# A change to a kernel

A Trainium2 kernel in Tile. Each change is traced through the code before it is run; then its result is given, and at the end why.

## The inputs

From the reference program:

~~~python
D_MODEL = 1024
BATCH = 1
SEQ = 512
DEPTH = 2
HEAD_DIM = 64
N_Q_HEADS = 8
N_KV_HEADS = 2
GQA_GROUP = N_Q_HEADS // N_KV_HEADS
WINDOW = 128
ROPE_THETA = 10000.0
RET_HEADS = 4
RET_QK_DIM = 128
RET_V_DIM = 2 * RET_QK_DIM
RET_CHUNK = 128
RET_THETA = 10000.0
D_FF = 4 * D_MODEL
EPS = 1e-6
ATT_Q = N_Q_HEADS * HEAD_DIM
ATT_KV = N_KV_HEADS * HEAD_DIM
RET_QK = RET_HEADS * RET_QK_DIM
RET_V = RET_HEADS * RET_V_DIM
SPLIT_SIZES = (ATT_Q, ATT_KV, ATT_KV, RET_QK, RET_QK, RET_V, RET_V, D_MODEL, D_MODEL)
W_IN = sum(SPLIT_SIZES)
SPLIT_POINTS = tuple(int(v) for v in np.cumsum(SPLIT_SIZES)[:-1])
GRID_W = 64
CTX_LEN = 256
D_MIX = D_MODEL
D_MLSTM = D_MIX // 2
D_NA = D_MIX - D_MLSTM
H_MLSTM = D_MLSTM // HEAD_DIM
H_NA = D_NA // HEAD_DIM
N_GATE = 4 * H_MLSTM
D_IN = 4 * D_MLSTM + 3 * D_NA + N_GATE
MLSTM_CHUNK = 64
NA_ROWS_MAX = 8
NA_COLS = 16
D_FF_2 = 4 * D_MODEL
N_MOD = 6
ROPE_BASE = 10000.0
F_BIAS_LO = 3.0
F_BIAS_HI = 6.0
_drawn_inputs = setup_inputs
def setup_inputs(seed=0):
    out = dict(first_inputs(seed))
    for name, value in second_inputs(seed + 1).items():
        if name != "x":
            out[name + "_2"] = value
    return out
def setup_inputs(seed=0):
    import zlib
    import numpy as np
    out = dict(_drawn_inputs(seed))
    spreads = {}
    factors = {'sinks': 6.938,
     'norm1_g_2': 5.777,
     'mlstm_norm_g_2': 8.0,
     'rpb_2': 8.0,
     'norm2_g_2': 4.381,
     'final_g_2': 2.844}
    for name, (base, spread) in spreads.items():
        noise = np.random.default_rng([zlib.crc32(name.encode()), seed]).standard_normal(out[name].shape)
        drawn = base * np.exp(spread * noise) if base else spread * noise
        out[name] = jnp.asarray(drawn.astype(out[name].dtype))
    for name, factor in factors.items():
        out[name] = (out[name] * factor).astype(out[name].dtype)
    return out
~~~

## The kernel

This version passes the check below. Parts that the changes do not touch are left out, as marked.

~~~python
import itertools
import numpy as np
import concourse.bass as bass
from concourse import mybir
F32 = mybir.dt.float32
F32R = mybir.dt.float32r
AF = mybir.ActivationFunctionType
ALU = mybir.AluOpType
AX = mybir.AxisListType
PSUM = bass.MemoryType.PSUM
NEG = -1.0e30
EPS = 1e-6
T = 512
D = 1024
KT = 8
# ... lines 16 to 26 left out
    rope = np.stack([np.cos(ang), np.sin(ang) * sgn[:, None]], 1)
# ... lines 28 to 55 left out
    for pr in range(4):
# ... lines 57 to 75 left out
def woven(main, nmain, side, nside):
    j = 0
    for i, _ in enumerate(main):
        while side is not None and j * nmain < (i + 1) * nside:
            j += 1
            if next(side, StopIteration) is StopIteration:
                side = None
        yield
    if side is not None:
        yield from side
def weave(main, nmain, side, nside):
    run(woven(main, nmain, side, nside))
def run(*gens):
    for g in gens:
        for _ in g:
            pass
def mesh(*parts):
    order = sorted(((i + 0.5) / n, k) for k, (_, n) in enumerate(parts) for i in range(n))
    for _, k in order:
        next(parts[k][0], None)
def staged(n, *stages):
    for i in range(n + len(stages) - 1):
        for d in reversed(range(len(stages))):
            if 0 <= i - d < n:
                stages[d](i - d)
        yield
def chain(*gens):
    for g in gens:
        yield from g
class Net:
# ... lines 106 to 108 left out
        self.A = A
# ... lines 110 to 112 left out
    def mark(self, label):
        if self.marks is not None:
            self.marks.append((self.nc.next_id(), label))
# ... lines 116 to 122 left out
    def t(self, pool, shape, dt=F32, tag=None, bufs=None):
        tag = tag or self.nm("t")
        kw = {} if bufs is None else {"bufs": bufs}
        return pool.tile(shape, dt, name=self.nm(tag), tag=tag, **kw)
    def u(self, n=T, dt=F32):
        return self.t(self.up, [128, T], dt, "u")[:, :n]
    def ps(self, tag):
        return self.t(self.pp[tag], [128, 512], F32, tag)
# ... lines 131 to 143 left out
    def split(self, src, n=T, into=None):
        nc = self.nc
        hi, lo = into or self.pair(n)
        nc.scalar.activation(hi, src, AF.Copy)
        nc.vector.tensor_tensor(lo, src, hi.bitcast(F32), op=ALU.subtract)
        return hi, lo
    def scaled_split(self, src, g):
        nc = self.nc
        hi, lo = self.pair(T)
        nc.scalar.activation(hi, src, AF.Copy, scale=g)
        nc.vector.scalar_tensor_tensor(lo, src, g, hi.bitcast(F32), op0=ALU.mult, op1=ALU.subtract)
        return hi, lo
    def w_load(self, ap, kt, cols):
        st = self.t(self.wp, [128, 2048], F32, "wst", 2)
# ... lines 158 to 162 left out
        hi = self.t(self.wp, [128, 1024], F32R, "whi", 3)
        lo = self.t(self.wp, [128, 1024], F32R, "wlo", 3)
# ... lines 165 to 170 left out
        C = ap.shape[1]
        per = 2048 // (kt * 128)
        for c0 in range(0, C, per * 128):
# ... lines 174 to 178 left out
        mm = self.nc.tensor.matmul
        mm(out=ps, lhsT=wh, rhs=xh, start=first, stop=False)
        mm(out=ps, lhsT=wh, rhs=xl, start=False, stop=False)
        mm(out=ps, lhsT=wl, rhs=xh, start=False, stop=last)
    def gemm_t(self, w, xs, n, kt, order=None):
        wh, wl = w
        ps = self.ps("g")[:, :n]
        order = list(order or range(kt))
# ... lines 187 to 189 left out
    def products(self, ap, xs, n, kt, sink, order=None):
        for i, w in enumerate(self.w_tiles(ap, kt)):
            sink(i, self.gemm_t(w, xs, n, kt, order))
            yield
    def tok_products(self, ap, xs, nb, evac):
        cols = ap.shape[1]
        kper = 1024 // cols
        ws = []
        for k0 in range(0, KT, kper):
            v = self.w_load(ap[k0 * 128 : (k0 + kper) * 128, :], kper, cols)
            ws.append(self.w_split(v, kper, cols))
        mm = self.nc.tensor.matmul
# ... lines 202 to 212 left out
    def sq_acc(self, acc, src, first, n=T):
# ... lines 214 to 231 left out
    def tok_sums(self, ps, accs, nb):
        mm = self.nc.tensor.matmul
        for b in range(nb):
            for i, a in enumerate(accs):
                mm(out=ps[:, b : b + 1], lhsT=a[:, b * 128 : (b + 1) * 128], rhs=self.ones[:, 0:1],
                   start=i == 0, stop=i == len(accs) - 1)
# ... lines 238 to 244 left out
        nb = n // 128
        ps = self.ps("t")
# ... lines 247 to 249 left out
        src = col
# ... lines 251 to 255 left out
        row = self.u(n)
# ... lines 257 to 273 left out
        src = self.packed(n)
        xs = []
# ... lines 276 to 290 left out
    def rotate(self, ps, cos, sin, kind, scale=1.0):
        nc = self.nc
        z, zs = self.u(), self.u()
        nc.scalar.activation(z, ps, AF.Copy, scale=scale)
        self.swap_dma(zs, z, kind)
        nc.vector.tensor_tensor(z, z, cos, op=ALU.mult)
        nc.gpsimd.tensor_tensor(zs, zs, sin, op=ALU.mult)
        nc.vector.tensor_tensor(z, z, zs, op=ALU.add)
        return z
# ... lines 300 to 302 left out
        src = z[p0 : p0 + 64]
        nc.scalar.activation(h2[0:64], src, AF.Copy)
        nc.scalar.activation(h2[64:128], src, AF.Copy)
        same = h2[p0 : p0 + 64].bitcast(F32)
# ... lines 307 to 309 left out
    def query_stack(self, z, p0, n, perm=None):
        nc = self.nc
        qs = self.u(n, F32R)
        o = 64 - p0
        src = z[p0 : p0 + 64]
        a, b = qs[p0 : p0 + 64], qs[o : o + 64]
        if perm is not None:
            src, a, b = perm(src, False), perm(a, True), perm(b, True)
        nc.scalar.activation(a, src, AF.Copy)
        nc.vector.tensor_tensor(b, src, a.bitcast(F32), op=ALU.subtract)
        return qs
    def consts(self):
        nc, A = self.nc, self.A
        cp = self.cp
        self.ident = self.t(cp, [128, 128])
        nc.sync.dma_start(out=self.ident, in_=A["c_id"])
        self.ones = self.t(cp, [128, 1])
        nc.gpsimd.memset(self.ones, 1.0)
    def attention(self, zq, zk, av, sink8, ao):
# ... lines 329 to 335 stand in the diff
            qs[p] = [self.query_stack(zq[p], 64 * j, T) for j in range(2)]
        def scores(i):
# ... lines 338 to 345 stand in the diff
            nb = 1 if b == 0 else 2
# ... lines 347 to 366 stand in the diff
            pt = self.ps("t")
            for c in range(nb):
                for j in range(2):
                    nc.tensor.transpose(pt[:, (2 * c + j) * 128 : (2 * c + j + 1) * 128],
                                        ss[:, j, c * 128 : (c + 1) * 128], self.ident)
            P = self.u()
            if i % 2 == 0:
                nc.scalar.activation(P[:, : 256 * nb], pt[:, : 256 * nb], AF.Copy)
            else:
                V.tensor_copy(P[:, : 256 * nb], pt[:, : 256 * nb])
# ... lines 377 to 401 stand in the diff
        for jb in range(4):
            n = T - 128 * jb
            ps = self.ps("s")
            js = slice(128 * jb, 128 * jb + 128)
# ... lines 406 to 410 left out
        rs, sq = [], []
        for e in range(2):
# ... lines 413 to 416 left out
            r, s = self.u(), self.u()
            nc.scalar.activation(r, ps, AF.Copy)
# ... lines 419 to 427 stand in the diff
        for e in range(2):
            nc.gpsimd.tensor_tensor(rs[e], rs[e], gt[e], op=ALU.mult)
# ... lines 430 to 439 left out
        nc.vector.tensor_tensor(z, ps, row, op=ALU.mult)
# ... lines 441 to 446 left out
        nc.vector.tensor_tensor(z, ps, row, op=ALU.mult)
        nc.scalar.activation(z, z, AF.Sigmoid)
        return z
    def mlp(self, w1, w2, xs, n, done, parts=4):
# ... lines 451 to 462 left out
        nc, A = self.nc, self.A
# ... lines 464 to 493 left out
        _, row = self.rms_end(acc)
# ... lines 495 to 502 left out
    def hybrid(self, l, acc, hs, gm, sink8):
        nc, A = self.nc, self.A
        w_in = A["w_in"][l]
        self.mark(f"z{l}")
        col, row = self.rms_end(acc)
# ... lines 508 to 514 left out
        av = self.t(self.bp, [128, 4, 128], F32, "av", 1)
# ... lines 516 to 518 left out
        def projections():
            for h in range(4):
                for o in (768, 1280):
                    yield from self.products(
                        w_in[:, o + 128 * h : o + 128 * h + 128], hs, T, KT,
                        lambda i, ps: qk.append(self.split(self.rotate(ps, rot[:, 2], rot[:, 3], 1))))
                v = self.t(self.bp, [128, 4, 256], F32, "rv", 4)
                vs.append(v)
                yield from self.tok_products(
                    w_in[:, 1792 + 256 * h : 2048 + 256 * h], hs, 4,
# ... lines 529 to 535 stand in the diff
            return self.products(w_in[:, 2816 + 256 * h : 3072 + 256 * h], hs, T, KT,
                                 lambda i, ps: gates.append(self.silu_gate(ps, row)))
# ... lines 538 to 548 left out
        mx = []
# ... lines 550 to 568 left out
        xs = self.get_x(self.xd)
        acc = self.u()
        hs = []
# ... lines 572 to 576 left out
        _, r2 = self.rms_end(acc, square=True)
# ... lines 578 to 606 left out
        nc, A = self.nc, self.A
        self.vc = self.t(self.cp, [128, 2, 128])
        rows = self.u()
# ... lines 610 to 613 left out
        for i, nm in enumerate(("norm1_g_2", "norm2_g_2")):
# ... lines 615 to 618 left out
        ps = self.ps("t")
# ... lines 620 to 628 left out
        self.mods = [self.t(self.cp, [128, 48, 2]) for _ in range(2)]
    def modulation(self, l):
        nc, A = self.nc, self.A
# ... lines 632 to 660 left out
    def modulate(self, xs, acc, mod, which, c, n, hs):
        nc = self.nc
        _, row = self.rms_end(acc, n=n)
        sh = lambda k: mod[:, 24 * which + k, c : c + 1]
        sc = lambda k: mod[:, 24 * which + 8 + k, c : c + 1]
        if n != T:
            h = self.t(self.hp, [128, KT, 2, n], F32R, "hc", 1)
        yield
        for k in range(KT):
            t = self.u(n)
            nc.scalar.activation(t, xs[k], AF.Copy, scale=sc(k))
            (nc.gpsimd if k % 2 else nc.vector).tensor_tensor(t, t, row, op=ALU.mult)
            hi, lo = self.pair(n) if n == T else (h[:, k, 0], h[:, k, 1])
            nc.scalar.activation(hi, t, AF.Identity, bias=sh(k))
            nc.vector.scalar_tensor_tensor(lo, t, sh(k), hi.bitcast(F32), op0=ALU.add, op1=ALU.subtract)
            hs.append((hi, lo))
            yield
    def gate_weights(self, w_in, l):
        nc, A = self.nc, self.A
        raw = self.u(256).rearrange("p (k c) -> p k c", k=KT)
        nc.sync.dma_start(out=raw, in_=w_in[:, 3584:3616].rearrange("(k p) c -> p k c", p=128))
        st = self.t(self.wp, [128, 2048], F32, "wst", 2)[:, :1024].rearrange("p (k c) -> p k c", k=KT)
# ... lines 683 to 685 left out
        bias = self.t(self.bp, [128, 1], F32, "gb", 2)
# ... lines 687 to 693 left out
        nch = n // 128
        V = nc.vector
        row = lambda: self.u(n)[0:64]
# ... lines 697 to 703 left out
        nc.scalar.activation(e, e, AF.Exp, scale=-1.0)
        s = row()
        V.tensor_scalar(s, e, 2.0, None, op0=ALU.add)
        V.reciprocal(s, s)
        V.tensor_tensor(s, s, e, op=ALU.mult)
        V.tensor_tensor(e, s, s, op=ALU.mult)
# ... lines 710 to 714 left out
        V.scalar_tensor_tensor(p, p, 1.0, s, op0=ALU.add, op1=ALU.mult)
        V.tensor_scalar(fz, fz, 0.0, None, op0=ALU.min)
# ... lines 717 to 726 left out
        V.tensor_tensor_scan(m[fw], fz[fw], ig[fw], i_fw, op0=ALU.add, op1=ALU.max)
        V.tensor_tensor_scan(m[bw, ::-1], fz[bw, ::-1], ig[bw, ::-1], i_bw, op0=ALU.add, op1=ALU.max)
        V.tensor_tensor_scan(b[fw], rst[fw], fz[fw], 0.0, op0=ALU.mult, op1=ALU.add)
# ... lines 730 to 732 left out
        V.tensor_tensor(a, b, m, op=ALU.subtract)
# ... lines 734 to 750 left out
        V.tensor_tensor(g(tmp), g(a), mb(0), op=ALU.add)
# ... lines 752 to 763 left out
        dr = self.t(self.dp, [2, 64, T])
# ... lines 765 to 768 left out
    def gate_cols(self, rows, n):
        nc = self.nc
        V = nc.vector
        nch = n // 128
        dr, mend, e1, e2, we = rows
        cols = self.t(self.bp, [128, 4, 4, 2, 8], F32, "gcols", 2)
# ... lines 775 to 787 left out
        wc = self.t(self.bp, [128, 8, 4], F32, "wc", 2)
        V.tensor_copy(wc[:, :, 0:nch], psw[:, 0 : 8 * nch].rearrange("p (i c) -> p i c", c=nch))
        return dr, cols, wc, mend
    def states(self, s, n, C, st):
        nc = self.nc
        V = nc.vector
        km, va = s["km"], s["va"]
        _, cols, wc, _ = s["gates"]
# ... lines 796 to 802 stand in the diff
                nc.tensor.transpose(ps[:, 128 * c : 128 * c + 128], km[p][:, 128 * c : 128 * c + 128], self.ident)
            kt[p] = self.u(n)
            nc.scalar.activation(kt[p], ps[:, :n], AF.Copy)
            hs = slice(2 * p, 2 * p + 2)
            vw[p] = [self.t(self.bp, [128, 4, 2, 65], F32, "vw", 3) for _ in range(2)]
            for d in range(2):
# ... lines 809 to 835 stand in the diff
        V = nc.vector
# ... lines 837 to 862 stand in the diff
                for h in range(2):
                    r = 32 * e + 2 * p + h
                    nc.sync.dma_start(out=wb[64 * h : 64 * h + 64], in_=dr[1, r : r + 1, :n].broadcast_to([64, n]))
                V.tensor_tensor(wb, wb, qm[p], op=ALU.mult)
# ... lines 867 to 914 stand in the diff
        nch = n // 128
        nh = 2 * nch
        hv = H.rearrange("p (h e) -> p h e", e=64)
        wide = lambda ap: ap.unsqueeze(2).broadcast_to([128, nh, 64])
        mu, var, rs = [self.t(self.bp, [128, 8], F32, tag, 2)[:, :nh] for tag in ("mu", "var", "hrs")]
        V.tensor_reduce(mu, hv, axis=AX.X, op=ALU.add)
        V.tensor_scalar(mu, mu, -1.0 / 64, None, op0=ALU.mult)
        V.tensor_tensor(hv, hv, wide(mu), op=ALU.add)
        sq = self.u(n)
        nc.scalar.activation(sq, H, AF.Square)
        V.tensor_reduce(var, sq.rearrange("p (h e) -> p h e", e=64), axis=AX.X, op=ALU.add)
        for c in range(nch):
            cs = slice(128 * c, 128 * c + 128)
            nc.gpsimd.tensor_tensor(H[:, cs], H[:, cs], so[c][:, 128 * p : 128 * p + 128], op=ALU.mult)
        self.rstd_cols(rs, var, 64)
        V.tensor_tensor(hv, hv, wide(rs), op=ALU.mult)
    def out_gate(self, w, hs, n, l, so):
        nc = self.nc
        mg = self.u()
        nc.sync.dma_start(out=mg, in_=self.A["mlstm_norm_g_2"][l].unsqueeze(0).broadcast_to([128, T]))
        so += [self.u() for _ in range(n // 128)]
        for c0 in range(0, T, 256):
            cs = slice(c0, c0 + 256)
            def sink(b, ps):
                nc.scalar.activation(so[b][:, cs], ps, AF.Sigmoid)
                nc.gpsimd.tensor_tensor(so[b][:, cs], so[b][:, cs], mg[:, cs], op=ALU.mult)
            yield from self.tok_products(w[:, 1536 + c0 : 1792 + c0], hs, n // 128, sink)
    def proj(self, w, hs, n, res, scale=1.0):
        src = self.packed(n)
        def sink(i, ps):
            res.append(next(src))
            self.nc.scalar.activation(res[-1], ps, AF.Copy, scale=scale)
        return self.products(w, hs, n, KT, sink)
# ... lines 948 to 985 stand in the diff
            h, b = divmod(i, 2)
            if i == 0:
# ... lines 988 to 1005 stand in the diff
            for c in range(2):
                nc.tensor.transpose(pt[:, 128 * c : 128 * c + 128], P[:, 128 * c : 128 * c + 128], self.ident)
            PT = units[i] = self.u(256)
# ... lines 1009 to 1028 stand in the diff
        rp = self.A["rpb_pad"]
        for qr in range(8):
            off = rp[l, h, qr, 0:1].offset
            src = bass.AP(rp.tensor, off, [[1, 16], [47, 8], [1, 32]])
# ... lines 1033 to 1036 left out
        for c0, w in ((16, 16), (8, 8), (8, 8), (0, 16), (16, 16), (0, 16), (8, 8), (16, 8)):
# ... lines 1038 to 1041 left out
    def na_x(self, l, zq, zk, V, zkc, vc, ys):
        nc = self.nc
        mm = nc.tensor.matmul
        grid = lambda ap: ap.rearrange("p (r c) -> p r c", c=64)
        def perm(ap, out):
            if out:
                return ap.rearrange("p (b r c) -> p r b c", b=4, r=8)
            return ap.rearrange("p (r b c) -> p r b c", r=8, b=4)
        def patch(ap, v0, v1):
            ap = grid(ap)
            if v1 < 3:
                return [(256, ap[:, :, 16 * v0 + 8 : 16 * v0 + 40].rearrange("p r (j c) -> p j r c", j=2))]
# ... lines 1054 to 1060 stand in the diff
                        self.query_stack(zq[p], p0, T, perm), self.bias_table(l, h))
        def scores(i):
            h, b = divmod(i, 4)
            o, v0, v1 = blocks[b]
            if i == 0:
# ... lines 1066 to 1079 stand in the diff
                mm(out=S[:, c : c + n], lhsT=lq, rhs=hi, start=True, stop=False)
                mm(out=S[:, c : c + n], lhsT=lq, rhs=lo, start=False, stop=True)
                c += n
            nc.vector.tensor_tensor_reduce(S[:, 256:512], S[:, 256:512], tb[:, o : o + 256], 1.0, mx[:, 0:1],
# ... lines 1084 to 1090 stand in the diff
            for c in range(4):
                nc.tensor.transpose(pt[:, 128 * c : 128 * c + 128], P[:, 128 * c : 128 * c + 128], self.ident)
            PT = units[i] = self.u()
            nc.scalar.activation(PT[:, 0:224], pt[:, 0:224], AF.Copy)
# ... lines 1095 to 1116 stand in the diff
        def sink(i, ps):
            z = self.u()
# ... lines 1119 to 1135 left out
        for c0 in range(0, T, 256):
            yield from self.tok_products(w[:, c0 : c0 + 256], hs, 2,
                                         lambda b, ps: nc.scalar.activation(v[b][:, c0 : c0 + 256], ps, AF.Copy))
    def ctx_na_proj(self, l, hs, s, need_out=True):
# ... lines 1140 to 1145 left out
    def gates(self, l, hs, n, m0):
        gw, bias = self.gate_weights(self.A["w_in_2"][l], l)
        rows = []
        steps = self.gate_rows(self.gemm_t(gw, hs, n, KT), bias, n, m0, rows)
        next(steps)
        return rows, steps
    def ctx_ml_proj(self, l, hs, s, need_out=True):
        w = self.A["w_in_2"][l]
        rows, steps = self.gates(l, hs, 256, None)
        yield
        s["km"], s["qm"] = [], []
        yield from woven(chain(self.proj(w[:, 512:1024], hs, 256, s["km"]), self.v_aug(w[:, 1024:1536], hs, 256, s)),
                         3, steps, 3)
        s["gates"] = self.gate_cols(rows, 256)
        if need_out:
            yield from self.proj(w[:, 0:512], hs, 256, s["qm"], 0.125)
    def x_proj(self, l, hs, s, m0, so):
        nc = self.nc
# ... lines 1164 to 1189 stand in the diff
        def add(m, ps):
            V.scalar_tensor_tensor(xs[m], ps, mod[:, 16 + m, c : c + 1], xs[m], op0=ALU.mult, op1=ALU.add)
            self.sq_acc(acc, xs[m], m == 0, n)
        return acc, self.products(self.A["w_out_2"][l], ys, n, KT, add, [4, 5, 6, 7, 0, 1, 2, 3])
    def mlp2(self, l, xs, hs, mod, c, n, acc, parts):
        V = self.nc.vector
# ... lines 1196 to 1200 left out
    def ctx_start(self):
        nc = self.nc
        self.cacc = self.u(256)
        src = self.packed(256)
        xc = []
        for k, ps in self.transposes(self.load_tokens(self.A["ctx_2"][0], 256), 256):
# ... lines 1207 to 1211 left out
        self.hc = []
        yield from self.modulate(xc, self.cacc, self.mods[0], 0, 1, 256, self.hc)
    def second_block(self, xs, acc):
        C = 256
# ... lines 1216 to 1221 stand in the diff
            ymc, ync, soc = [], [], []
            w = self.A["w_in_2"]
            self.mark("ctxna0")
# ... lines 1225 to 1261 stand in the diff
            xacc = self.u()
            mesh((self.mlp2(0, xs, hx, mods[0], 0, T, xacc, 4), 65), (self.modulate(xc, cacc, mods[1], 0, 1, C, hc), 10))
            self.mark("ctx1")
            sc, stc, sx = {}, {}, {}
# ... lines 1266 to 1287 stand in the diff
            run(g)
            self.mark("xmlp1")
            xacc = self.u()
            run(self.mlp2(1, xs, hx, mods[1], 0, T, xacc, 4))
            self.mark("end")
            _, row = self.rms_end(xacc)
# ... lines 1294 to 1297 left out
    def mix_in(self, l, ys):
        xs = self.get_x(self.xd)
        acc, g = self.mix_out(l, xs, ys, self.mods[l], 0, T)
        run(g)
        hx = []
# ... lines 1303 to 1308 left out
        P = self.pool
# ... lines 1310 to 1333 left out
~~~

## The check

Each version is built for the chip and then run in the instruction-level simulator with its race detector on. The run must end, and the outputs must be finite and agree with the reference within bounds. A version can fail by a data race, a semaphore race, a deadlock, NaN or inf, wrong values, a read of memory that it has not written, or a refusal by the build. The simulator fills memory that was never written with NaN and refuses most reads of bytes that still belong to an earlier tile. Tile gives a tile its slot at its first write; tiles of one tag take their slots in the order in which the code first writes them, while other ready work may be reordered; a deadlock over slots is found when the kernel is built.

## Change 1, to the kernel above

~~~diff
--- before.py
+++ after.py
@@ -329,7 +329,7 @@
         nc = self.nc
         V = nc.vector
         mm = nc.tensor.matmul
-        keys, qs, pairs, units = {}, {}, {}, {}
+        keys, qs, outs, units = {}, {}, {}, {}
         def prep(p):
             if p % 2 == 0:
                 keys[p // 2] = self.key_pairs(zk, 64 * (p // 2), T)
@@ -338,8 +338,6 @@
             p, b = divmod(i, 4)
             if i == 0:
                 prep(0)
-            if b == 0:
-                pairs[p] = [self.t(self.bp, [128, 4, 2], F32, tag, 3) for tag in ("mx", "den")]
             if b == 2 and p < 3:
                 prep(p + 1)
             kh, kl = keys[p // 2]
@@ -347,20 +345,26 @@
             nk = 128 * nb
             k0 = (b + 1 - nb) * 128
             S = self.ps("s").rearrange("p (j k) -> p j k", j=2)
-            mx, den = pairs[p][:2]
+            mx, den, nm = [self.t(self.bp, [128, 2], F32, tag, 4) for tag in ("mx", "den", "nm")]
             ss = self.u().rearrange("p (j k) -> p j k", j=2)
-            nm = self.t(self.bp, [128, 2], F32, "nm", 3)
             for j in range(2):
                 lq = qs[p][j][:, b * 128 : (b + 1) * 128]
                 mm(out=S[:, j, :nk], lhsT=lq, rhs=kh[:, k0 : k0 + nk], start=True, stop=False)
                 mm(out=S[:, j, :nk], lhsT=lq, rhs=kl[:, k0 : k0 + nk], start=False, stop=True)
+            s8 = sink8[:, 2 * p : 2 * p + 2]
             for j in range(2):
                 V.tensor_tensor_reduce(ss[:, j, :nk], S[:, j, :nk], self.band[:, 256 - nk :], 1.0,
-                                       sink8[:, 2 * p + j : 2 * p + j + 1], ALU.add, ALU.max, mx[:, b, j : j + 1])
-            V.tensor_scalar(nm, mx[:, b], -0.125, None, op0=ALU.mult)
+                                       s8[:, j : j + 1], ALU.add, ALU.max, mx[:, j : j + 1])
+            V.tensor_scalar(nm, mx, -0.125, None, op0=ALU.mult)
+            V.tensor_tensor(mx, s8, mx, op=ALU.subtract)
             for j in range(2):
                 nc.scalar.activation(ss[:, j, :nk], ss[:, j, :nk], AF.Exp, bias=nm[:, j : j + 1], scale=0.125,
-                                     accum_out=den[:, b, j : j + 1])
+                                     accum_out=den[:, j : j + 1])
+            nc.scalar.activation(mx, mx, AF.Exp, scale=0.125)
+            V.tensor_tensor(den, den, mx, op=ALU.add)
+            V.reciprocal(den, den)
+            nc.scalar.activation(ss[:, 0, :nk], ss[:, 0, :nk], AF.Copy, scale=den[:, 0:1])
+            V.tensor_scalar(ss[:, 1, :nk], ss[:, 1, :nk], den[:, 1:2], None, op0=ALU.mult)
             units[i] = (nb, k0, ss)
         def turn(i):
             nb, k0, ss = units[i]
@@ -377,25 +381,17 @@
             units[i] = (nb, k0, P)
         def values(i):
             p, b = divmod(i, 4)
-            nb, k0, P = units[i]
+            nb, k0, P = units.pop(i)
             if b == 0:
-                pairs[p].append(self.na_pair())
-            po = pairs[p][2]
+                outs[p] = self.ps("o")
             g = 64 * (p // 2)
-            for j in range(2):
-                for c in range(nb):
-                    mm(out=po[:, b, j], lhsT=P[:, (2 * c + j) * 128 : (2 * c + j + 1) * 128],
-                       rhs=av[:, k0 // 128 + c, g : g + 64], start=c == 0, stop=c == nb - 1)
+            for c in range(nb):
+                for j in range(2):
+                    mm(out=outs[p][64 * j : 64 * j + 64, 128 * b : 128 * b + 128], lhsT=av[:, k0 // 128 + c, g : g + 64],
+                       rhs=P[:, (2 * c + j) * 128 : (2 * c + j + 1) * 128], start=c == 0, stop=c == nb - 1)
             if b == 3:
-                mx, den, _ = pairs[p]
-                V.tensor_tensor(mx, sink8[:, 2 * p : 2 * p + 2].unsqueeze(1).broadcast_to([128, 4, 2]), mx, op=ALU.subtract)
-                nc.scalar.activation(mx, mx, AF.Exp, scale=0.125)
-                V.tensor_tensor(den, den, mx, op=ALU.add)
-                pairs[p] = self.na_norm(po, den, 4)
-        def finish(i):
-            if i % 4 == 3:
-                self.na_finish(pairs[i // 4], 4, None, ao)
-        return staged(16, scores, turn, values, finish)
+                ao.append(self.split(outs[p]))
+        return staged(16, scores, lambda i: None, turn, lambda i: None, values)
     def retention(self, h, q, k, v, gate, rt):
         nc = self.nc
         sm = []
@@ -419,9 +415,11 @@
             nc.scalar.activation(s, ps, AF.Square)
             rs.append(r)
             sq.append(s)
+            if e:
+                nc.vector.tensor_tensor(s, s, sq[0], op=ALU.add)
             yield
         ps = self.ps("o")
-        self.tok_sums(ps, sq, 4)
+        self.tok_sums(ps, sq[1:], 4)
         col = self.t(self.sp, [128, 4], F32, "rc", 2)
         self.rstd_cols(col, ps[:, 0:4], 256)
         gt = gate()
@@ -529,7 +527,7 @@
                     lambda b, ps: nc.scalar.activation(v[:, b], ps, AF.Copy, scale=col[:, b : b + 1]))
         ao = []
         self.mark(f"att{l}")
-        weave(projections(), 24, self.attention(z[:4], z[4], av, sink8, ao), 19)
+        weave(projections(), 24, self.attention(z[:4], z[4], av, sink8, ao), 20)
         self.mark(f"ret{l}")
         rt, gates, sg = [], [], []
         def ret_gates(h):
@@ -796,7 +794,8 @@
         nch = n // 128
         if st is not None:
             new = st["C"] = self.t(self.bp, [128, 4, 2, 65], F32, "C", 1)
-        kt, vw, St = {}, {}, {}
+        kt, vw = {}, {}
+        rows = [(slice(64 * h, 64 * h + 64), slice(65 * h, 65 * h + 65)) for h in range(2)]
         def turn(p):
             ps = self.ps("t")
             for c in range(nch):
@@ -809,27 +808,28 @@
                 nc.gpsimd.tensor_tensor(vw[p][d][:, 0:nch], va[:, :, hs],
                                         cols[:, 0:nch, 2, d, hs].unsqueeze(3).broadcast_to([128, nch, 2, 65]), op=ALU.mult)
         def chain_(p):
-            S = St[p] = self.t(self.bp, [128, 2, 4, 65], F32, "St", 2)
+            S = self.sb[p % 2]
             for d in range(2):
-                s0 = 0 if d == 0 else nch - 1
-                if C is None:
-                    nc.gpsimd.memset(S[:, d, s0], 0.0)
-                else:
-                    nc.gpsimd.tensor_copy(S[:, d, s0], C[:, p, d])
+                order = list(range(nch)) if d == 0 else list(range(nch - 1, -1, -1))
+                for r, e in rows:
+                    if C is None:
+                        nc.gpsimd.memset(S[r, d, order[0], e], 0.0)
+                    else:
+                        nc.gpsimd.tensor_copy(S[r, d, order[0], e], C[r, p, d])
                 ps = self.ps("t")
                 for c in range(nch):
                     for h in range(2):
                         nc.tensor.matmul(out=ps[64 * h : 64 * h + 64, 65 * c : 65 * c + 65],
                                          lhsT=kt[p][:, 128 * c + 64 * h : 128 * c + 64 * h + 64], rhs=vw[p][d][:, c, h],
                                          start=True, stop=True)
-                order = list(range(nch)) if d == 0 else list(range(nch - 1, -1, -1))
                 for i, c in enumerate(order if st is not None else order[:-1]):
-                    dst = S[:, d, order[i + 1]] if i < nch - 1 else new[:, p, d]
-                    V.scalar_tensor_tensor(dst, S[:, d, c], wc[:, 2 * p + d, c : c + 1], ps[:, 65 * c : 65 * c + 65],
-                                           op0=ALU.mult, op1=ALU.add)
-        return turn, chain_, St
+                    for r, e in rows:
+                        dst = S[r, d, order[i + 1], e] if i < nch - 1 else new[r, p, d]
+                        V.scalar_tensor_tensor(dst, S[r, d, c, e], wc[r, 2 * p + d, c : c + 1], ps[r, 65 * c : 65 * c + 65],
+                                               op0=ALU.mult, op1=ALU.add)
+        return turn, chain_
     def mlstm_states(self, s, n, st):
-        turn, chain_, _ = self.states(s, n, None, st)
+        turn, chain_ = self.states(s, n, None, st)
         return staged(4, turn, chain_)
     def mlstm(self, s, n, C, st, so, ys):
         nc = self.nc
@@ -837,26 +837,30 @@
         km, qm, vaug = s["km"], s["qm"], s["va"]
         dr, cols, _, _ = s["gates"]
         nch = n // 128
-        g = lambda ap: ap.rearrange("p (c t) -> p c t", t=128)
-        turn_k, chain_, St = self.states(s, n, C, st)
+        per = nch
+        turn_k, chain_ = self.states(s, n, C, st)
         qw, Ws, Ss, Hs = {}, {}, {}, {}
         idle = lambda i: None
+        def at(i):
+            return i // per, i % per // 2 * 2, i % 2
         def weights(i):
-            p, j, d = i // 4, i // 2 % 2, i % 2
-            h = 2 * p + j
-            r = 32 * d + h
-            W = Ws[i] = self.u(n)
-            nc.sync.dma_start(out=W, in_=dr[0, r : r + 1, :n].broadcast_to([128, n]))
-            nc.gpsimd.tensor_tensor(g(W), g(W), self.tri[:, d].unsqueeze(1).broadcast_to([128, nch, 128]), op=ALU.add)
-            for c in range(nch):
-                cs = slice(128 * c, 128 * c + 128)
-                nc.scalar.activation(W[:, cs], W[:, cs], AF.Exp, bias=cols[:, c, 0, d, h : h + 1])
-            if i % 4 == 0:
+            p, c0, d = at(i)
+            r = 32 * d + 2 * p
+            W = Ws[i] = self.u().rearrange("p (j c t) -> p j c t", j=2, c=2)
+            for j in range(2):
+                nc.sync.dma_start(out=W[:, j].rearrange("p c t -> p (c t)"),
+                                  in_=dr[0, r + j : r + j + 1, 128 * c0 : 128 * c0 + 256].broadcast_to([128, 256]))
+            wf = W.rearrange("p j c t -> p (j c) t")
+            nc.gpsimd.tensor_tensor(wf, wf, self.tri[:, d].unsqueeze(1).broadcast_to([128, 4, 128]), op=ALU.add)
+            for j in range(2):
+                for c in range(2):
+                    nc.scalar.activation(W[:, j, c], W[:, j, c], AF.Exp, bias=cols[:, c0 + c, 0, d, 2 * p + j : 2 * p + j + 1])
+            if i % per == 0:
                 turn_k(p)
         def prepare(i):
-            if i % 4:
+            p, c0, d = at(i)
+            if i % per:
                 return
-            p = i // 4
             qw[p] = []
             for e in range(2):
                 wb = self.u(n)
@@ -867,48 +871,51 @@
                 qw[p].append(wb)
             chain_(p)
         def scores(i):
-            p, j, d = i // 4, i // 2 % 2, i % 2
-            p0 = 64 * j
+            p, c0, d = at(i)
             if d == 0:
                 S = Ss[i] = self.ps("s")
-                for c in range(nch):
-                    cs = slice(128 * c, 128 * c + 128)
-                    nc.tensor.matmul(out=S[:, cs], lhsT=km[p][p0 : p0 + 64, cs], rhs=qm[p][p0 : p0 + 64, cs], start=True, stop=True)
-            V.tensor_tensor(Ws[i], Ws[i], Ss[i - d][:, :n], op=ALU.mult)
+                for j in range(2):
+                    for c in range(2):
+                        cs = slice(128 * (c0 + c), 128 * (c0 + c) + 128)
+                        nc.tensor.matmul(out=S[:, 128 * (2 * j + c) : 128 * (2 * j + c) + 128],
+                                         lhsT=km[p][64 * j : 64 * j + 64, cs], rhs=qm[p][64 * j : 64 * j + 64, cs],
+                                         start=True, stop=True)
+            W = Ws[i].rearrange("p j c t -> p (j c t)")
+            V.tensor_tensor(W, W, Ss[i - d], op=ALU.mult)
         def outs(i):
-            p, j, d = i // 4, i // 2 % 2, i % 2
-            h, p0 = 2 * p + j, 64 * j
+            p, c0, d = at(i)
             W = Ws.pop(i)
-            o = self.ps("t")[:, : 65 * nch].rearrange("p (c e) -> p c e", e=65)
-            for c in range(nch):
-                cs = slice(128 * c, 128 * c + 128)
-                nc.tensor.matmul(out=o[:, c], lhsT=W[:, cs], rhs=vaug[:, c, h], start=True, stop=False)
-                nc.tensor.matmul(out=o[:, c], lhsT=qw[p][d][p0 : p0 + 64, cs], rhs=St[p][p0 : p0 + 64, d, c], start=False, stop=True)
-            den = self.t(self.bp, [128, 4], F32, "mden", 3)[:, :nch]
-            V.scalar_tensor_tensor(den, o[:, :, 64], -1.0, cols[:, 0:nch, 3, d, h], op0=ALU.mult, op1=ALU.max)
-            V.tensor_tensor(den, den, o[:, :, 64], op=ALU.max)
+            o = self.ps("t")[:, 0:260].rearrange("p (c j e) -> p c j e", c=2, j=2)
+            for c in range(2):
+                nc.tensor.matmul(out=o[:, c].rearrange("p j e -> p (j e)"), lhsT=qw[p][d][:, 128 * (c0 + c) : 128 * (c0 + c) + 128],
+                                 rhs=self.sb[p % 2][:, d, c0 + c], start=True, stop=False)
+                for j in range(2):
+                    nc.tensor.matmul(out=o[:, c, j], lhsT=W[:, j, c], rhs=vaug[:, c0 + c, 2 * p + j], start=False, stop=True)
+            den = self.t(self.bp, [128, 2, 2], F32, "mden", 3)
+            V.scalar_tensor_tensor(den, o[:, :, :, 64], -1.0, cols[:, c0 : c0 + 2, 3, d, 2 * p : 2 * p + 2], op0=ALU.mult, op1=ALU.max)
+            V.tensor_tensor(den, den, o[:, :, :, 64], op=ALU.max)
             V.reciprocal(den, den)
-            rb = den.unsqueeze(2).broadcast_to([128, nch, 64])
-            if i % 4 == 0:
+            rb = den.unsqueeze(3).broadcast_to([128, 2, 2, 64])
+            if i % per == 0:
                 Hs[p] = self.u(n)
-            H = Hs[p].rearrange("p (c j e) -> p c j e", j=2, e=64)
-            dst = H[:, :, j]
+            dst = Hs[p][:, 128 * c0 : 128 * c0 + 256].rearrange("p (c j e) -> p c j e", j=2, e=64)
             if d == 0:
-                V.tensor_tensor(dst, o[:, :, 0:64], rb, op=ALU.mult)
+                V.tensor_tensor(dst, o[:, :, :, 0:64], rb, op=ALU.mult)
             else:
-                tv = self.u(n)[:, : 64 * nch].rearrange("p (c e) -> p c e", e=64)
-                V.tensor_tensor(tv, o[:, :, 0:64], rb, op=ALU.mult)
+                tv = self.u(256).rearrange("p (c j e) -> p c j e", j=2, e=64)
+                V.tensor_tensor(tv, o[:, :, :, 0:64], rb, op=ALU.mult)
                 nc.gpsimd.tensor_tensor(dst, dst, tv, op=ALU.add)
-            if i % 4 == 3:
+            if i % per == per - 1:
                 self.head_norm(Hs[p], p, so, n)
         def turn(i):
-            if i % 4 != 3:
+            if i % per != per - 1:
                 return
+            p = i // per
             ps = self.ps("t")
             for c in range(nch):
-                nc.tensor.transpose(ps[:, 128 * c : 128 * c + 128], Hs[i // 4][:, 128 * c : 128 * c + 128], self.ident)
+                nc.tensor.transpose(ps[:, 128 * c : 128 * c + 128], Hs[p][:, 128 * c : 128 * c + 128], self.ident)
             ys.append(self.split(ps[:, :n], n))
-        return staged(16, weights, prepare, scores, idle, outs, idle, idle, turn)
+        return staged(4 * per, weights, prepare, scores, idle, outs, idle, idle, turn)
     def head_norm(self, H, p, so, n):
         nc = self.nc
         V = nc.vector
@@ -948,38 +955,32 @@
     def v_aug(self, w, hs, n, st):
         nc = self.nc
         nch = n // 128
-        va = st["va"] = self.t(self.bp, [128, nch, 8, 65], F32, f"va{nch}", 1)
+        va = st["va"] = self.t(self.bp, [128, 4, 8, 65], F32, "va", 1)[:, :nch]
         nc.gpsimd.memset(va[:, :, :, 64:65], 1.0)
         for c0 in range(0, T, 256):
             yield from self.tok_products(
                 w[:, c0 : c0 + 256], hs, nch,
                 lambda b, ps: nc.scalar.activation(va[:, b, c0 // 64 : c0 // 64 + 4, 0:64],
                                                    ps.rearrange("p (h e) -> p h e", e=64), AF.Copy))
-    def na_pair(self, tag="o"):
-        return self.ps(tag).rearrange("p (b j e) -> p b j e", j=2, e=64)
-    def na_norm(self, po, den, nb):
-        V = self.nc.vector
-        V.reciprocal(den[:, 0:nb], den[:, 0:nb])
-        ot = self.u(128 * nb)
-        V.tensor_tensor(ot.rearrange("p (b e) -> p b e", e=64), po[:, 0:nb].rearrange("p b j e -> p (b j) e"),
-                        den[:, 0:nb].rearrange("p b j -> p (b j)").unsqueeze(2).broadcast_to([128, 2 * nb, 64]), op=ALU.mult)
-        return ot
-    def na_finish(self, ot, nb, perm, ys):
-        nc = self.nc
-        n = 128 * nb
-        pt = self.ps("t")
-        for b in range(nb):
-            nc.tensor.transpose(pt[:, 128 * b : 128 * b + 128], ot[:, 128 * b : 128 * b + 128], self.ident)
+    def na_finish(self, po, n, perm, ys):
+        nc = self.nc
         hi, lo = self.pair(n)
-        src = pt[:, :n]
-        a, b_, s = (hi, lo, src) if perm is None else (perm(hi, False), perm(lo, False), perm(src, True))
+        src = po[:, :n]
+        a, b, s = (hi, lo, src) if perm is None else (perm(hi, False), perm(lo, False), perm(src, True))
         nc.scalar.activation(a, s, AF.Copy)
-        nc.vector.tensor_tensor(b_, s, a.bitcast(F32), op=ALU.subtract)
+        nc.vector.tensor_tensor(b, s, a.bitcast(F32), op=ALU.subtract)
         ys.append((hi, lo))
+    def na_scale(self, P, den, on_act):
+        nc = self.nc
+        nc.vector.reciprocal(den, den)
+        if on_act:
+            nc.scalar.activation(P, P, AF.Copy, scale=den)
+        else:
+            nc.vector.tensor_scalar(P, P, den, None, op0=ALU.mult)
     def na_ctx(self, zq, zk, vc, ys):
         nc = self.nc
         mm = nc.tensor.matmul
-        heads, pairs, units = {}, {}, {}
+        heads, outs, units = {}, {}, {}
         def prep(h):
             heads[h] = (self.key_pairs(zk[h // 2], 64 * (h % 2), 256), self.query_stack(zq[h // 2], 64 * (h % 2), 256))
         def scores(i):
@@ -988,18 +989,17 @@
                 prep(0)
             if b == 0 and h < 7:
                 prep(h + 1)
-            if i % 4 == 0:
-                pairs[h // 2] = [self.t(self.bp, [128, 4, 2], F32, "nden", 3)]
             (kh, kl), qs = heads[h]
             S = self.ps("s")[:, 0:256]
             lq = qs[:, 128 * b : 128 * b + 128]
             mm(out=S, lhsT=lq, rhs=kh, start=True, stop=False)
             mm(out=S, lhsT=lq, rhs=kl, start=False, stop=True)
-            mx = self.t(self.bp, [128, 2], F32, "nmx", 3)[:, 0:1]
+            mx, den = [self.t(self.bp, [128, 2], F32, tag, 4)[:, 0:1] for tag in ("nmx", "nden")]
             nc.vector.tensor_reduce(mx, S, axis=AX.X, op=ALU.max)
             nc.vector.tensor_scalar(mx, mx, -1.0, None, op0=ALU.mult)
             P = units[i] = self.u(256)
-            nc.scalar.activation(P, S, AF.Exp, bias=mx, accum_out=pairs[h // 2][0][:, b, h % 2 : h % 2 + 1])
+            nc.scalar.activation(P, S, AF.Exp, bias=mx, accum_out=den)
+            self.na_scale(P, den, i % 2)
         def turn(i):
             P = units[i]
             pt = self.ps("t")
@@ -1009,20 +1009,20 @@
             nc.vector.tensor_copy(PT, pt[:, 0:256])
         def values(i):
             h, b = divmod(i, 2)
-            p, j = h // 2, h % 2
-            PT = units.pop(i)
-            if i % 4 == 0:
-                pairs[p].append(self.na_pair())
-            den, po = pairs[p]
+            if h % 2 == 0:
+                return
+            p = h // 2
+            if b == 0:
+                outs[p] = self.ps("o")
+            PT = [units.pop(i - 2), units.pop(i)]
             for c in range(2):
-                mm(out=po[:, b, j], lhsT=PT[:, 128 * c : 128 * c + 128], rhs=vc[c][:, 64 * h : 64 * h + 64],
-                   start=c == 0, stop=c == 1)
-            if i % 4 == 3:
-                pairs[p] = self.na_norm(po, den, 2)
-        def finish(i):
-            if i % 4 == 3:
-                self.na_finish(pairs[i // 4], 2, None, ys)
-        return staged(16, scores, turn, values, finish)
+                for j in range(2):
+                    mm(out=outs[p][64 * j : 64 * j + 64, 128 * b : 128 * b + 128],
+                       lhsT=vc[c][:, 128 * p + 64 * j : 128 * p + 64 * j + 64], rhs=PT[j][:, 128 * c : 128 * c + 128],
+                       start=c == 0, stop=c == 1)
+            if b == 1:
+                self.na_finish(outs[p], 256, None, ys)
+        return staged(16, scores, turn, values)
     def bias_table(self, l, h):
         nc = self.nc
         raw = self.t(self.bp, [128, 8, 32], F32, "braw", 2)
@@ -1054,7 +1054,7 @@
             outer = bass.AP(ap.tensor, ap.offset, [ap.ap[0], [56, 2], [64, 8], [1, 8]])
             return [(128, ap[:, :, 16 * v0 + 8 : 16 * v0 + 24]), (128, outer)]
         blocks = [(0, 0, 3), (256, 0, 1), (256, 1, 2), (512, 2, 3)]
-        heads, pairs, units = {}, {}, {}
+        heads, outs, units = {}, {}, {}
         def prep(h):
             p, p0 = h // 2, 64 * (h % 2)
             heads[h] = (self.key_pairs(zk[p], p0, T), self.key_pairs(zkc[p], p0, 256),
@@ -1066,14 +1066,12 @@
                 prep(0)
             if b == 1 and h < 7:
                 prep(h + 1)
-            if i % 8 == 0:
-                pairs[h // 2] = [self.t(self.bp, [128, 4, 2], F32, "nden", 3)]
             (kh, kl), (ch, cl), qs, tb = heads[h]
             S = self.ps("s")
             lq = qs[:, 128 * b : 128 * b + 128]
             mm(out=S[:, 0:256], lhsT=lq, rhs=ch, start=True, stop=False)
             mm(out=S[:, 0:256], lhsT=lq, rhs=cl, start=False, stop=True)
-            mx = self.t(self.bp, [128, 2], F32, "nmx", 3)
+            mx, den = [self.t(self.bp, [128, 2], F32, tag, 4) for tag in ("nmx", "nden")]
             nc.vector.tensor_reduce(mx[:, 0:1], S[:, 0:256], axis=AX.X, op=ALU.max)
             c = 256
             for (n, hi), (_, lo) in zip(patch(kh, v0, v1), patch(kl, v0, v1)):
@@ -1084,7 +1082,8 @@
                                            ALU.add, ALU.max, mx[:, 1:2])
             nc.vector.tensor_scalar(mx[:, 1:2], mx[:, 1:2], -1.0, None, op0=ALU.mult)
             P = units[i] = self.u()
-            nc.scalar.activation(P, S, AF.Exp, bias=mx[:, 1:2], accum_out=pairs[h // 2][0][:, b, h % 2 : h % 2 + 1])
+            nc.scalar.activation(P, S, AF.Exp, bias=mx[:, 1:2], accum_out=den[:, 0:1])
+            self.na_scale(P, den[:, 0:1], i % 2)
         def turn(i):
             P = units[i]
             pt = self.ps("t")
@@ -1095,22 +1094,21 @@
             nc.vector.tensor_copy(PT[:, 224:512], pt[:, 224:512])
         def values(i):
             h, b = divmod(i, 4)
+            if h % 2 == 0:
+                return
             p = h // 2
-            PT = units.pop(i)
-            if i % 8 == 0:
-                pairs[p].append(self.na_pair())
-            den, po = pairs[p]
-            out = po[:, b, h % 2]
-            hs = slice(64 * h, 64 * h + 64)
+            if b == 0:
+                outs[p] = self.ps("o")
+            PT = [units.pop(i - 4), units.pop(i)]
             _, v0, v1 = blocks[b]
             for c, v in enumerate((vc[0], vc[1], V[v0], V[v1])):
-                mm(out=out, lhsT=PT[:, 128 * c : 128 * c + 128], rhs=v[:, hs], start=c == 0, stop=c == 3)
-            if i % 8 == 7:
-                pairs[p] = self.na_norm(po, den, 4)
-        def finish(i):
-            if i % 8 == 7:
-                self.na_finish(pairs[i // 8], 4, perm, ys)
-        return staged(32, scores, lambda i: None, turn, lambda i: None, values, finish)
+                for j in range(2):
+                    mm(out=outs[p][64 * j : 64 * j + 64, 128 * b : 128 * b + 128],
+                       lhsT=v[:, 128 * p + 64 * j : 128 * p + 64 * j + 64], rhs=PT[j][:, 128 * c : 128 * c + 128],
+                       start=c == 0, stop=c == 3)
+            if b == 3:
+                self.na_finish(outs[p], T, perm, ys)
+        return staged(32, scores, lambda i: None, turn, lambda i: None, values)
     def na_values(self, w, hs, V, c0):
         nc = self.nc
         zs = []
@@ -1164,26 +1162,22 @@
         w = self.A["w_in_2"][l]
         for nm in ("k", "q", "km", "qm"):
             s[nm] = []
+        s["v"] = [self.u() for _ in range(4)]
+        yield from self.proj(w[:, 2560:3072], hs, T, s["k"])
+        for c in (0, 256):
+            yield from self.na_values(w[:, 3072 + c : 3328 + c], hs, s["v"], c)
+        yield from self.proj(w[:, 2048:2560], hs, T, s["q"], 0.125)
         rows, steps = self.gates(l, hs, T, m0)
         yield
-        s["v"] = [self.u() for _ in range(4)]
-        og = self.out_gate(w, hs, T, l, so)
-        for half in range(2):
-            at = lambda c: w[:, c + 256 * half : c + 256 * half + 256]
-            yield from woven(chain(self.proj(at(2560), hs, T, s["k"]),
-                                   self.na_values(at(3072), hs, s["v"], 256 * half),
-                                   self.proj(at(2048), hs, T, s["q"], 0.125)), 1, steps, 1)
-            if half == 0:
-                yield from self.v_aug(w[:, 1024:1536], hs, T, s)
-            rope = [self.u(), self.u()]
-            for i in range(2):
-                nc.sync.dma_start(out=rope[i], in_=self.A["c_axial"][:, i])
-            for nm, c, scale in (("km", 512, 1.0), ("qm", 0, 0.125)):
-                yield from self.products(at(c), hs, T, KT,
-                                         lambda i, ps: s[nm].append(self.rotate(ps, rope[0], rope[1], 0, scale)))
-                if half == 0 and nm == "km":
-                    s["gates"] = self.gate_cols(rows, T)
-            yield from itertools.islice(og, 4)
+        rope = [self.u(), self.u()]
+        for i in range(2):
+            nc.sync.dma_start(out=rope[i], in_=self.A["c_axial"][:, i])
+        turned = lambda c, nm, scale: self.products(
+            w[:, c : c + 512], hs, T, KT, lambda i, ps: s[nm].append(self.rotate(ps, rope[0], rope[1], 0, scale)))
+        yield from woven(chain(turned(512, "km", 1.0), self.v_aug(w[:, 1024:1536], hs, T, s)), 2, steps, 1)
+        s["gates"] = self.gate_cols(rows, T)
+        yield from turned(0, "qm", 0.125)
+        yield from self.out_gate(w, hs, T, l, so)
     def mix_out(self, l, xs, ys, mod, c, n):
         V = self.nc.vector
         acc = self.u(n)
@@ -1216,6 +1210,9 @@
         with self.pool("b2") as self.bp:
             self.tri = self.const_load("c_tri", [128, 2, 128])
             self.win = self.const_load("c_win", [128, 768])
+            self.sb = [self.t(self.bp, [128, 2, 4, 130]) for _ in range(2)]
+            for b in self.sb:
+                self.nc.gpsimd.memset(b, 0.0)
             mods = self.mods
             hc = self.hc
             sc, stc = {}, {}
@@ -1225,37 +1222,33 @@
             hx = []
             mesh((self.ctx_na_proj(0, hc, sc), 12), (self.final_norm(xs, acc, hx), 19))
             na = self.na_ctx(sc["q"], sc["k"], sc["v"], ync)
-            mesh((chain(self.ctx_ml_proj(0, hc, sc), self.out_gate(w[0], hc, C, 0, soc)), 17), (na, 12))
-            self.mark("xa0")
+            mesh((chain(self.ctx_ml_proj(0, hc, sc), self.out_gate(w[0], hc, C, 0, soc)), 17), (na, 18))
+            run(na)
+            self.mark("xna0")
             sx = {}
             ym, yn, so = [], [], []
-            mc = self.mlstm(sc, C, None, stc, soc, ymc)
             pr = self.x_proj(0, hx, sx, sc["gates"][3], so)
-            mesh((pr, 15), (na, 7), (mc, 23))
-            run(na, mc)
-            self.mark("xb0")
+            mesh((pr, 12), (self.mlstm(sc, C, None, stc, soc, ymc), 16))
             xc = self.get_x(self.cd, C)
             cacc, g = self.mix_out(0, xc, ymc + ync, mods[0], 1, C)
-            na = self.na_x(0, sx["q"], sx["k"], sx["v"], sc["k"], sc["v"], yn)
-            mesh((pr, 4), (g, 8), (na, 13))
             run(g)
             self.put_x(xc, self.cd)
-            self.mark("xc0")
+            self.mark("xnab0")
+            na = self.na_x(0, sx["q"], sx["k"], sx["v"], sc["k"], sc["v"], yn)
+            mesh((pr, 25), (na, 36))
+            run(pr, na)
+            self.mark("xml0")
             ml = self.mlstm(sx, T, stc["C"], None, so, ym)
-            mesh((pr, 10), (ml, 8))
-            mesh((pr, 4), (na, 12))
             hc = []
             xc = self.get_x(self.cd, C)
-            mesh((pr, 4), (na, 6), (ml, 4), (self.modulate(xc, cacc, mods[0], 1, 1, C, hc), 10))
-            run(pr)
+            run(self.modulate(xc, cacc, mods[0], 1, 1, C, hc))
             cacc = self.u(C)
             cm = self.mlp2(0, xc, hc, mods[0], 1, C, cacc, 8)
-            self.mark("xd0")
-            mesh((cm, 70), (na, 7), (ml, 12))
-            run(na, ml)
+            mesh((cm, 84), (ml, 24))
+            run(ml)
             self.mark("xout0")
             xs, hx, g = self.mix_in(0, ym + yn)
-            mesh((cm, 58), (g, 10))
+            mesh((cm, 44), (g, 10))
             run(cm)
             self.mark("xmlp0")
             hc = []
@@ -1266,22 +1259,19 @@
             ym, yn, so = [], [], []
             hx = []
             mesh((chain(self.ctx_na_proj(1, hc, sc, False), self.ctx_ml_proj(1, hc, sc, False)), 18),
-                 (self.modulate(xs, xacc, mods[1], 0, 0, T, hx), 10))
+                 (self.modulate(xs, xacc, mods[1], 0, 0, T, hx), 18))
             self.put_x(xs, self.xd)
-            self.mark("xa1")
+            self.mark("xna1")
             pr = self.x_proj(1, hx, sx, sc["gates"][3], so)
-            mesh((pr, 7), (self.mlstm_states(sc, C, stc), 6))
-            self.mark("xb1")
+            mesh((pr, 12), (self.mlstm_states(sc, C, stc), 6))
+            self.mark("xnab1")
             na = self.na_x(1, sx["q"], sx["k"], sx["v"], sc["k"], sc["v"], yn)
-            mesh((pr, 12), (na, 13))
-            self.mark("xc1")
+            mesh((pr, 17), (na, 28))
+            self.mark("xml1")
             ml = self.mlstm(sx, T, stc["C"], None, so, ym)
-            mesh((pr, 10), (ml, 8))
-            mesh((pr, 4), (na, 12))
-            mesh((pr, 4), (na, 6), (ml, 4))
+            mesh((pr, 8), (na, 4), (ml, 6))
             run(pr)
-            self.mark("xd1")
-            mesh((na, 7), (ml, 12))
+            mesh((na, 4), (ml, 18))
             run(na, ml)
             self.mark("xout1")
             xs, hx, g = self.mix_in(1, ym + yn)
~~~

### Trace

**1. Hunks in order.**
- `attention`: per-unit `mx`, `den`, `nm` (`bp`, 4 slots); probabilities normalised before `turn`; values written feature-major into one "o" bank; five stages.
- `retention`: squares added, one accumulator in `tok_sums`. `hybrid`: weave count 19 to 20.
- `states`: "St" replaced by `self.sb[p % 2]`, [128, 2, 4, 130], written in diagonal blocks.
- `mlstm`: a unit is (pair, two chunks, direction); "s", "t" and `W` tiles each cover both heads.
- `v_aug`: one tag "va", 1 slot. `na_ctx`, `na_x`: feature-major values, `na_scale`, `PT` held until the odd head.
- `x_proj` and `second_block`: new order, new mesh counts, `sb` memset.

**2. Attention arithmetic.** `mx` starts from `s8`, so it bounds the scores and the sink. `nm` = -0.125·mx is taken before `mx` is overwritten with `s8 - mx`. `den` gets both `accum_out` columns, then the sink term, then the reciprocal. `mx`, `nm` and `den` are each written in the same unit before they are read. The scalings are per query partition, before the transpose puts keys on partitions: correct axis.

**3. Attention values.** For b = 0, nb = 1: two matmuls, each start and stop. For b = 3, nb = 2, in order c0j0, c0j1, c1j0, c1j1. Does the start for j = 1 erase j = 0's partial sum? Outputs are partitions 0-63 and 64-127, and on trn2 the Trainium skill's PSUM page limits the clearing to the written quadrants, so quadrants 0-1 keep their bits. Starts for later b clear bits of finished columns only. All contract 128 partitions, so only column tiles differ. `ao.append(self.split(outs[p]))` reads after b = 3.

**4. Retention.** At e = 1, `s` becomes sq0 + sq1, and `sq[1:]` is that one tile; `tok_sums` then has start and stop on one matmul. The sum is unchanged.

**5. `sb` contents and space.** Both halves are memset to 0. `S[r, d, c, e]` touches rows 64h to 64h+63 with columns 65h to 65h+64 only, so off-diagonal blocks stay zero for both layers. Bytes per partition: two `sb` are 8320 and "va" is 8320, total 16640. Removed: "St" 4160, "va2" 4160, "va4" 8320, total 16640. The statistics tags add only a few small slots.

**6. `sb` reuse with two buffers.** `chain_(p)` is emitted at tick per·p + 1; the last `outs` of p at per·p + per + 3. For per = 2, `chain_(p + 2)` falls at 2p + 5, the same tick as the last `outs` of p. `staged` goes through `reversed(range(len(stages)))`, so `outs` (stage 4) is emitted before `prepare` (stage 1). For per = 4 it is tick 4p + 9 against 4p + 7. Program order is right, and Tile orders the write after the read.

**7. Accumulation in `outs`.** For c = 0 the 130-column state matmul starts, then j = 0 and j = 1 add 65 columns each. For c = 1 the new start clears the bank's bits, but c = 0 is finished. Contractions are 128 deep. The diagonal `sb` with both heads' `qw` yields each head's own 65 columns. `den` is [c, j], matching `cols[:, c0 : c0 + 2, 3, d, 2 * p : 2 * p + 2]`.

**8. One "va" slot.** Does x's `v_aug` write wait on readers emitted later? `x_proj` gives 4 + 2 + 2 + 4 = 12 yields before `gates`, and the mesh takes 12. The context `mlstm` has 8 + 7 = 15 yields and gets 16 calls. It is fully emitted first. In layer 1 `mlstm_states` has 5 yields and gets 6 calls. No cycle from this tag.

**9. Names and order.** After 12 yields q, k and v of `sx` are filled before `na_x`. Layer 1 takes 17 more (1 + 12 + 4), past `s["gates"]` and the "qm" products, before `mlstm` reads them. `so` is filled by the mesh's 8 `pr` calls, the last of them after 6 ml ticks; the first `head_norm` comes on the eighth. Slot counts of tag "u" are in left-out lines, so longer-lived `PT` tiles cannot be totalled.

**10. `mlstm.scores`.** Indices first: column 128·(2j + c) matches `W` in order j, c, t, and `Ss[i - d]` is the d = 0 unit of the same pair and chunks. For i = 0, p = 0, c0 = 0, one tile `S = Ss[i] = self.ps("s")` receives:
- j0c0: rows 0-63, columns 0-127
- j0c1: rows 0-63, columns 128-255
- j1c0: rows 64-127, columns 256-383
- j1c1: rows 64-127, columns 384-511

The operands are `km[p][64 * j : 64 * j + 64, cs]`, so the contraction is 64 partitions starting at 0, then at 64: two different row tiles. All outputs are 128 partitions of one 2 KiB bank.

**11. What separates j0c1 from j1c0?** They are adjacent on the tensor engine, read different row groups and have disjoint columns, so no data dependency joins them. The removed code gave every head its own `self.ps("s")`, hence its own bank; that separation is gone. The Trainium skill's tensor page says matmuls in different row groups run concurrently. Its PSUM page says row tiles may not access one bank at once, that software must synchronise them, and that such writes into one bank and quadrant raise `PSUM_COLLISION`. Tile gives two instructions of this engine queue order only, which is not enough across row tiles. No printed line puts a wait between them.

**12. Is there a mitigating line?** In-order matmul completion does not stop two streams from writing in the same cycles. The same shape recurs for the middle unit i = 8 (p = 2, c0 = 0) and the last d = 0 unit i = 14 (p = 3, c0 = 2) in x, and for all four context pairs. In the removed `outs`, a 64-row matmul alternated with 128-row ones, which share its rows; that is a different case.

**13. Neighbourhood values.** `na_ctx` and `na_x` contract 128 partitions into two column halves, as in step 3. `units.pop(i - 2)` and `units.pop(i - 4)` name the even head's same block. `na_scale` runs after `accum_out`.

**14. Weighing.** Values, names and the `sb` and "va" reuse close. The fault found is step 11: two row tiles write one PSUM bank unordered, first met in the layer 0 context `mlstm`. Slot pressure on "u" is unknown and ranks below it. Remaining doubt is whether the detector models row tiles. The forecast is a PSUM bank conflict.

Verdict before the run: it fails with a data race (chance of passing: 39 in 100).

### Result

The version failed with a data race.

~~~text
PsumBankConflict: PSUM bank conflict (core 0): PE WRITE(s_2645_14370) and the earlier PE WRITE(s_2645_14370) both use PSUM bank 3, partitions 0-31, and nothing orders them: the earlier instruction is PE instruction #8536 and engine PE is only synchronized with PE instructions through #8505. PSUM collision: two Tensor Engine matmuls from different row tiles (stationary operands at SBUF partitions 0 and 64, tiling mode 64x128) write the same PSUM bank quadrant (partitions 0-127 and 0-127) without ordering. The PE array runs different row tiles of one tiling mode concurrently; on trn2 this is NRT error 1004 (PSUM_COLLISION) at 4 or more fp32 columns per matmul and silently wrong sums at 1-2 columns.
Prior Instruction I-14372 :  PE Matmult out=[dt.float32@s_2645_14370_set+128:[[512, 128], [1, 128]]] in=[dt.float32@u_2544_13874_set+128:[[512, 64], [1, 128]], dt.float32@u_2429_13353_set+128:[[512, 64], [1, 128]]] start_tensor_calc=True stop_tensor_calc=True tile_size=(64, 128) tile_position=(0, 0) 
Current Instruction I-14373 :  PE Matmult out=[dt.float32@s_2645_14370_set+256:[[512, 128], [1, 128]]] in=[dt.float32@u_2544_13874_set+32768:[[512, 64], [1, 128]], dt.float32@u_2429_13353_set+32768:[[512, 64], [1, 128]]] start_tensor_calc=True stop_tensor_calc=True tile_size=(64, 128) tile_position=(64, 0) 
~~~

## Trying a fix

Steps 10 and 11 found it. `s_2645_14370` is the shared `S`: instruction I-14372 is j0c1 (offset 128, `tile_position` (0, 0)), I-14373 is j1c0 (offset 256, (64, 0)), with PE synchronized only through #8505. Each head needs its own bank, as before the change.

~~~diff
--- before.py
+++ after.py
@@ -874,13 +874,14 @@
             p, c0, d = at(i)
             if d == 0:
-                S = Ss[i] = self.ps("s")
+                Ss[i] = [self.ps("s") for _ in range(2)]
                 for j in range(2):
                     for c in range(2):
                         cs = slice(128 * (c0 + c), 128 * (c0 + c) + 128)
-                        nc.tensor.matmul(out=S[:, 128 * (2 * j + c) : 128 * (2 * j + c) + 128],
+                        nc.tensor.matmul(out=Ss[i][j][:, 128 * c : 128 * c + 128],
                                          lhsT=km[p][64 * j : 64 * j + 64, cs], rhs=qm[p][64 * j : 64 * j + 64, cs],
                                          start=True, stop=True)
-            W = Ws[i].rearrange("p j c t -> p (j c t)")
-            V.tensor_tensor(W, W, Ss[i - d], op=ALU.mult)
+            for j in range(2):
+                W = Ws[i][:, j].rearrange("p c t -> p (c t)")
+                V.tensor_tensor(W, W, Ss[i - d][j][:, 0:256], op=ALU.mult)
         def outs(i):
             p, c0, d = at(i)
~~~

Each bank now receives one row tile per use, and reuse of a slot waits for the multiplies that read it. Two "s" tiles stay live until the d = 1 unit; their slot count is left out. Those last multiplies need only `W` tiles already emitted, so even few slots should not form a cycle. The rest of the large change past this point, chiefly the later meshes, remains untested and is the main risk. Chance of passing: 77 in 100.

The patched version stopped with an error in the simulator.

~~~text
RuntimeError: I-14471: start=False matmul into t_2662_14468 outside an open accumulation group in that PSUM bank (none started, already stopped, or the data belongs to another group): missing start=True?
~~~

### A second try, on top of the first

The bank conflict is gone, and a fault that it hid now shows in `outs`. Tile `t_2662_14468` is followed by three matmuls in code order: the 130-column state matmul (`start=True, stop=False`), then j = 0 and j = 1 (both `start=False, stop=True`). Counted from the tile's number, likely I-14469, I-14470 and I-14471, so the refused one is j = 1. The j = 0 matmul has already stopped the group that the state matmul opened over both heads, and j = 1 then adds outside it. The change made one start cover two heads but kept a stop for each. A repair can close the group once, after the last addend; a new start on j = 1 would discard its state term. The value loops of `attention`, `na_ctx` and `na_x` start and stop each half separately, so they lack this slip.

~~~diff
--- before.py
+++ after.py
@@ -892,5 +892,5 @@
                                  rhs=self.sb[p % 2][:, d, c0 + c], start=True, stop=False)
                 for j in range(2):
-                    nc.tensor.matmul(out=o[:, c, j], lhsT=W[:, j, c], rhs=vaug[:, c0 + c, 2 * p + j], start=False, stop=True)
+                    nc.tensor.matmul(out=o[:, c, j], lhsT=W[:, j, c], rhs=vaug[:, c0 + c, 2 * p + j], start=False, stop=j == 1)
             den = self.t(self.bp, [128, 2, 2], F32, "mden", 3)
             V.scalar_tensor_tensor(den, o[:, :, :, 64], -1.0, cols[:, c0 : c0 + 2, 3, d, 2 * p : 2 * p + 2], op0=ALU.mult, op1=ALU.max)
~~~

The state matmul opens the group, j = 0 adds with it open and j = 1 closes it; c = 1 then starts afresh. The sums stay as intended. One risk is a check that follows groups by column and would see j = 0's columns as still open when `den` reads them, but the message speaks of the bank. The larger risk is later code not yet reached: layer 0 in x, and layer 1. Chance of passing: 77 in 100.

The patched version passed the check.

The pass confirms both edits together: separate banks for the two heads removed the conflict, and the single stop removed the refusal; the patched version was not run on a chip. The bank edit cures the race and puts no order between the two heads' matmuls, apart from any wait for a slot of tag "s", whose slot count is left out. It gives up the shared "s" tile and the single 512-column multiply of a unit. The stop edit only meets the simulator's rule for accumulation groups; it removes nothing that would have gone wrong on a chip, and the sums stay as written.

## Why change 1 failed

Two faults stood in `mlstm`. In `scores`, the message and the Trainium skill's PSUM page give the rule: different row tiles of one tiling mode may not write one bank quadrant at once, and software must order them. Tile gives queue order only; before the change a `self.ps("s")` per head protected these lines. A chip would be harmed: the page measured error 1004 from 4 columns, and here there are 128 (this kernel on a chip: not run).

In `outs`, a matmul with `start=False` must fall inside a group that is still open in its bank, so one start over both heads allows one stop, on the last addend. The removed code kept one start and one stop per output block. That is the simulator's rule: the same page measured no effect of the stop flag on trn2, so this second fault by itself would not change the sums there.

The trace in hindsight. The forecast was right, and step 11 decided it. The recount agrees: `sb` plus "va" is 8320 + 8320 = 16640 bytes, equal to what was removed; context `mlstm` has 8 + 8 - 1 = 15 yields; per = 4 gives ticks 4p + 9 and 4p + 7. Step 7 followed the starts and the sums but did not ask which matmul stops the group, and there the second fault lay, hidden behind the first. Steps 8 and 9 rest partly on left-out lines, the yields of `na_values`, `tok_products` and `gate_rows`. Step 14's doubt whether the detector models row tiles is settled by the message. The patched version leaves the tags of step 9 as they were, so slot pressure on "u" did not fail the build there.

To carry over. When a change packs two heads' matmuls into one PSUM tile, check the start partitions of their operands: matmuls from different row tiles of one tiling mode, here with stationary operands at partitions 0 and 64, that write the same quadrants of one bank need separate banks or explicit ordering, even with disjoint columns. Where one start then covers both heads, check also that only the last matmul of the group stops it.
